# A change to a kernel

A Trainium2 kernel in raw Bass. Each change is traced through the code before it is run; then its result is given, and at the end why.

## The inputs

From the reference program:

~~~python
D_MODEL = 2048
BATCH = 1
SEQ = 512
DEPTH = 2
CHUNK = 64
HEAD_DIM = 64
D_MIX = D_MODEL
A_HEADS = (D_MIX // 2) // HEAD_DIM
A_WIDTH = A_HEADS * HEAD_DIM
A_LEFT_CHUNKS = 8
A_BAND = (A_LEFT_CHUNKS + 1) * CHUNK
MAX_REL_DIST = 128
B_HEADS = (D_MIX - A_WIDTH) // HEAD_DIM
B_WIDTH = B_HEADS * HEAD_DIM
B_KV_HEADS = max(1, B_HEADS // 8)
B_KV_WIDTH = B_KV_HEADS * HEAD_DIM
B_WINDOW = 128
B_BAND_CHUNKS = max(1, B_WINDOW // CHUNK)
B_BAND = B_BAND_CHUNKS * CHUNK
ROPE_THETA = 10000.0
EPS = 1e-6
NEG = -1e30
COL_SIZES = [A_WIDTH, A_WIDTH, A_WIDTH, A_WIDTH, B_WIDTH, B_KV_WIDTH, B_KV_WIDTH, B_WIDTH]
D_IN = sum(COL_SIZES)
SPLITS = [int(v) for v in np.cumsum(COL_SIZES)[:-1]]
kernel_name = "hybrid_chunked_relbias_swa_sink_gated"
_drawn_inputs = setup_inputs
def setup_inputs(seed: int = 0) -> dict:
    key = jax.random.key(seed)
    ks = jax.random.split(key, 8)
    x = jax.random.normal(ks[0], (BATCH, SEQ, D_MODEL), jnp.float32)
    norm_g = 1.0 + 0.02 * jax.random.normal(ks[1], (DEPTH, D_MODEL), jnp.float32)
    w_in = jax.random.normal(ks[2], (DEPTH, D_MODEL, D_IN), jnp.float32) * (D_MODEL ** -0.5)
    a_rel_bias = 0.1 * jax.random.normal(ks[3], (DEPTH, A_HEADS, 2 * MAX_REL_DIST + 1), jnp.float32)
    b_sinks = 0.5 * jax.random.normal(ks[4], (DEPTH, B_HEADS), jnp.float32)
    w_out = jax.random.normal(ks[5], (DEPTH, D_MIX, D_MODEL), jnp.float32) * (D_MIX ** -0.5)
    final_norm_g = 1.0 + 0.02 * jax.random.normal(ks[6], (D_MODEL,), jnp.float32)
    return {"x": x, "norm_g": norm_g, "w_in": w_in, "a_rel_bias": a_rel_bias,
            "b_sinks": b_sinks, "w_out": w_out, "final_norm_g": final_norm_g}
def setup_inputs(seed=0):
    import zlib
    import numpy as np
    out = dict(_drawn_inputs(seed))
    spreads = {}
    factors = {'norm_g': 8.0, 'a_rel_bias': 8.0, 'b_sinks': 8.0, 'final_norm_g': 2.79}
    for name, (base, spread) in spreads.items():
        noise = np.random.default_rng([zlib.crc32(name.encode()), seed]).standard_normal(out[name].shape)
        drawn = base * np.exp(spread * noise) if base else spread * noise
        out[name] = __import__('jax').numpy.asarray(drawn.astype(out[name].dtype))
    for name, factor in factors.items():
        out[name] = (out[name] * factor).astype(out[name].dtype)
    return out
~~~

## The kernel

This version passes the check below. Parts that the changes do not touch are left out, as marked.

~~~python
from contextlib import ExitStack
import numpy as np
import concourse.bass as bass
from concourse import mybir
F32 = mybir.dt.float32
F32R = mybir.dt.float32r
ALU = mybir.AluOpType
ACT = mybir.ActivationFunctionType
P = 128
SEQ = 512
D_MODEL = 2048
DEPTH = 2
# ... lines 13 to 25 left out
PAIRS = A_WIDTH // P
PTS = 4
# ... lines 28 to 37 left out
V_LAYER = PAIRS + 1
ROPES = PAIRS + 1
# ... lines 40 to 42 left out
SUM_END = (OUT_TILES // 2, OUT_TILES // 2 - 1)
SUM_K = 5
CHUNKS = (("s", 0), ("s", 1), ("s", 2), ("s", 3), ("s", 4), ("p", 0), ("p", 1), ("p", 2))
BLOCKS = 7 * P
PLAIN = 4 * P
N_PLAIN = KT // 2 - SUM_K
SUM_PLACES = 3
SUM_TURNS = tuple(len(range(p, SUM_K, SUM_PLACES)) for p in range(SUM_PLACES))
PLAIN_FIRST = (SUM_PLACES * BLOCKS, SUM_PLACES * BLOCKS + PLAIN, SUM_PLACES * BLOCKS - PLAIN)
W11, W12, S3, W22, S1, S2, S4 = range(7)
# ... lines 53 to 59 stand in the diff
IN_FIRST = (0, PLAIN, PLAIN + BLOCKS, PLAIN + 2 * BLOCKS, PLAIN + 3 * BLOCKS)
IN_TURNS = (1, 2, 2, 2, 1)
HI_AHEAD = 3
LO_AHEAD = 2
# ... lines 64 to 69 stand in the diff
PV_A = (8, 14)
HALF_OUT_AT = (8, 14)
SUM_HALVES_AT = (12, 15)
TANH_AT, TURN_V_AT, GATE_AT = 3, 4, 5
HI_Q_AT, LO_Q_AT, HI_K_AT, LO_K_AT = 11, 12, 12, 13
SCORES_B = (2, 5, 8, 11, 15, 18, 21, 24, 28, 31, 34, 37, 41, 44, 47, 50)
TURN_AT = 3
VALUES_AT = 5
TILES_B = (("q", 2), ("q", 3), ("g", 0), ("q", 4), ("q", 5), ("g", 1), ("q", 6), ("q", 7),
           ("g", 2), ("g", 3), ("g", 4), ("g", 5), ("g", 6), ("g", 7))
# ... lines 80 to 92 left out
def trunk(nc, xT, w, rb, sinks, gains, cos, sin, eye, flip, ext, xs, ys, out):
    with ExitStack() as ctx:
# ... lines 95 to 98 left out
        def sem(name):
            return ctx.enter_context(nc.semaphore(name))
# ... lines 101 to 113 left out
        k_st = sb("k_st", [P, 2, 2, SEQ], F32R)
# ... lines 115 to 151 left out
        k_hi2, k_lo2 = k_st[:, 0, :, :], k_st[:, 1, :, :]
# ... lines 153 to 179 left out
        h_sum_lo = sem("h_sum_lo")
# ... lines 181 to 194 left out
        nsink_set = sem("nsink_set")
        acc_done = [sem("acc_done0"), sem("acc_done1")]
        ms_done = sem("ms_done")
        sqrt_done = sem("sqrt_done")
        root_done = sem("root_done")
        spread_done = sem("spread_done")
        rstd_done = sem("rstd_done")
        tanh_done = sem("tanh_done")
        gate_done = sem("gate_done")
        q_hi_done = sem("q_hi_done")
# ... lines 205 to 210 stand in the diff
        v_turned = sem("v_turned")
        v_hi_done = sem("v_hi_done")
        v_done = sem("v_done")
        strips_in = sem("strips_in")
        s_done = sem("s_done")
        biased = sem("biased")
        low_biased = sem("low_biased")
        exp_done = sem("exp_done")
        den_done = sem("den_done")
        rden_done = sem("rden_done")
# ... lines 221 to 256 left out
        def pair_a(L, a):
            return L * (2 * PAIRS) + a
# ... lines 259 to 278 left out
        def chunk(c):
            return slice(c * KC * P, (c + 1) * KC * P)
        def att_a(L, a):
            return pair_a(L, a), L * V_LAYER + a, step_a(L, a)
        def xy_tile(j):
            if isinstance(j, int):
                return xy[:, j, :]
            return xy[:, bass.ds(j, 1), :].rearrange("p o s -> p (o s)")
        def turned_views(pt, ps, e):
            i = e % QT
            first = pt[:, i * P:(i + 1) * P]
            dst = bass.AP(tensor=first.tensor, offset=first.offset,
                          ap=[list(first.ap[0]), [PT_STEP, i + 1], [1, P]])
# ... lines 292 to 299 left out
        def turned_b(n):
            return [(keys, slice(j0 * 256, (j0 + nj) * 256)) for j0, nj, keys in runs(n)]
# ... lines 302 to 310 left out
        def tokens(h):
            return slice(h * SEQ // 2, (h + 1) * SEQ // 2)
# ... lines 313 to 317 left out
        k_f = k_st[:, :, :, :].rearrange("p a h c -> p (a h c)")
        def nth(L, o):
            return sum(SUM_END[l] - SUM_FIRST for l in range(L)) + o - SUM_FIRST
        def place(i):
            kind, n = CHUNKS[i]
            if kind == "s":
                return slice(n % SUM_PLACES * BLOCKS, (n % SUM_PLACES + 1) * BLOCKS)
            return slice(PLAIN_FIRST[n], PLAIN_FIRST[n] + PLAIN)
        def block_of(buf, n, b):
            first = n % SUM_PLACES * BLOCKS + b * P
            return buf[:, first:first + P]
        def y_sum(part, j):
# ... lines 330 to 333 left out
            first = (2048 if i == 3 else 0) + (part * 2 + r) * SEQ
            return buf[:, first:first + SEQ]
# ... lines 336 to 346 left out
        def in_place(i):
            kind, n = IN_CHUNKS[i]
            first = IN_FIRST[IN_PLACE[i]]
            return slice(first, first + (BLOCKS if kind == "s" else PLAIN))
        def in_block(buf, i, b):
            first = IN_FIRST[IN_PLACE[i]] + b * P
            return buf[:, first:first + P]
# ... lines 354 to 358 left out
        def in_passed(eng, L, u, j):
            half, i = divmod(j, 8)
            if i == 7:
                eng.wait_ge(proj_done, tile0(L) + (u * 4) + (2 * half + 3))
            else:
                eng.wait_ge(in_done, L * (IN_PAIRS * 7 + PTS - 1) + (u * 14 + (half * 7 + i + PTS - 14)))
# ... lines 365 to 384 left out
        def carry_wait(eng):
            eng.sem_inc(carried, 1)
        @block.sync
        def _(sp):
# ... lines 389 to 397 left out
            def swap(L, r, tile, src):
                sp.wait_ge(proj_free, tile + 1)
                carry_wait(sp)
                if r:
                    sp.wait_ge(rope_done, L * ROPES + r)
                    carry_wait(sp)
                for i in range(4):
                    sp.dma_start(t_sw[32 * i:32 * i + 32, :], src[32 * (i ^ 1):32 * (i ^ 1) + 32, :]).then_inc(swapped, 16)
            def load_residual(L, j, par):
                with sp.If(L < 1):
                    rows = xT[:, j, :] if isinstance(j, int) else xT[:, bass.ds(j, 1), :].rearrange("p o s -> p (o s)")
# ... lines 409 to 422 left out
            def load_place(l, o, i, lows):
# ... lines 424 to 426 left out
                first = place(i).start
                t, q = divmod(c if kind == "s" else SUM_K + c, PTS)
                sp.dma_start(raw_f[:, first:first + PLAIN], w[n + t][:, q * PLAIN:(q + 1) * PLAIN]
                             ).then_inc((sum_in[c % SUM_PLACES] if kind == "s" else plain_in[c]), 16)
            def load_out(l):
                exchange(l, 1)
                for o in range(SUM_FIRST, SUM_END[l]):
# ... lines 434 to 439 left out
                    for par in range(2):
                        sp.sem_inc(w_in[par], 16)
# ... lines 442 to 453 left out
                else:
                    exchange(l, OUT_TILES // 2 - 1)
            def load_in(T, L, u, j):
                T = T + u * 4
                i = j % 8
                kind, c = IN_CHUNKS[i]
                t, q = divmod(c if kind == "s" else IN_SUM_K + c, PTS)
                first = in_place(i).start
                rows = w_v[bass.ds((T + (j // 8 * 2 + t)) * P, P), q * PLAIN:(q + 1) * PLAIN]
# ... lines 463 to 468 stand in the diff
                sp.dma_start(ys[bass.ds(a * P, P), :], xy[:, Y_STAGE, :]).then_inc(y_kept, 16)
            def load_chunk(n, c):
                sp.dma_start(w_raw[:, n % 2, chunk(c)], w[n][:, chunk(c)]).then_inc(w_first[n][c], 16)
            def load_x(c):
                k, n = X_FIRST[c], X_TILES[c]
                sp.dma_start(xy[:, k:k + n, :], xT[:, k:k + n, :]).then_inc(x_in[c], 16)
            sp.sem_inc(y_kept, 16)
            for c in range(PTS):
                pieces = [i for i in range(len(X_TILES)) if X_FIRST[i] // KC == c]
# ... lines 478 to 490 left out
            for c in range(PTS):
                sp.wait_ge(w_lo_done, c + 1)
                load_chunk(2, c)
            with sp.Fori(0, DEPTH) as L:
                T = tile0(L)
                with sp.If(L > 0):
                    prefetch(T, 0)
                prefetch(T, 1)
                for j in range(4):
# ... lines 500 to 505 stand in the diff
                    for j in range(Y_BEHIND, Y_BEHIND + 16):
# ... lines 507 to 512 stand in the diff
                for j in range(Y_BEHIND, 16):
                    load_in(T, L, PAIRS - 1, j)
                for par in range(2):
                    sp.sem_inc(w_in[par], 32)
                for s in range(2):
# ... lines 518 to 523 stand in the diff
                    sp.dma_start(dst[:, :], src).then_inc(tables_in, 16)
                sp.wait_ge(proj_done, T + (A_SLOTS + 1))
                sp.wait_ge(y_kept, L * (16 * (PAIRS - 2)) + 16 * (PAIRS - 1))
# ... lines 527 to 532 stand in the diff
                for s in range(len(TILES_B)):
                    prefetch(T + (A_SLOTS + 4), s)
                    if s > 0 and TILES_B[s - 1][0] == "q":
                        b = TILES_B[s - 1][1]
                        swap(L, b + 1, queries_tile(T, b), t_queries(b))
                sp.wait_ge(q_done, pair_b(L, PAIRS))
                carry_wait(sp)
                with sp.If(L > 0):
                    sp.wait_ge(x_stored, 16 * OUT_TILES)
                for s in range(2):
# ... lines 543 to 545 left out
                carry_wait(sp)
# ... lines 547 to 559 left out
        def _(pe):
# ... lines 561 to 580 left out
                if count is not None:
                    mm.then_inc(count, 1)
            def wait_bank(T, s):
                pe.wait_ge(proj_free, T + (s - 1))
            def turn_v(v):
                pe.wait_ge(proj_free, v)
                for t in range(QT):
                    mm = pe.transpose(ps_o[0][:, t * P:(t + 1) * P], t_v[:, t * P:(t + 1) * P], eye_sb[:, :])
                mm.then_inc(v_turned, 1)
            def scores_a(g, v, e0, e):
# ... lines 591 to 597 stand in the diff
                dst = score_bank(e)[:, 0:n]
                qs = q_st[:, h, i * P:(i + 1) * P]
                if i == 0:
                    both = score_bank(e)[:, 0:2 * P].rearrange("p (w c) -> p w c", w=2)
                    pe.matmul(both, qs, k_st[:, :, h, 0:P], start=True, stop=True).then_inc(s_done, 1)
                    return
                pe.matmul(dst, qs, k_hi2[:, h, 0:n], start=True, stop=False)
                pe.matmul(dst, qs, k_lo2[:, h, 0:n], start=False, stop=True).then_inc(s_done, 1)
            def turn_a(e0, e):
                i = e % QT
# ... lines 608 to 618 left out
                    pe.wait_ge(o_sum, g * 2 + 1)
                pe.wait_ge(pt_done, e0 + (h + 1) * QT)
                for kt in range(QT):
                    for part in (pt_hi, pt_lo):
                        mm = pe.matmul(ps_o[0][:, kt * P:SEQ], a_v[:, kt, h * P:(h + 1) * P],
                                       part[:, kt * (PT_STEP + P):kt * PT_STEP + SEQ],
                                       start=(kt == 0 and part is pt_hi), stop=(kt == QT - 1 and part is pt_lo))
                mm.then_inc(o_done, 1)
            def scores_b(L, n):
                D = n // E_B
# ... lines 629 to 635 stand in the diff
                        dst = ps_s[j][:, r * 256:(r + 1) * 256].rearrange("p (w c) -> p w c", w=2)[:, :, 0:keys]
                        mm = pe.matmul(dst, q_b[:, r, c, :, :].rearrange("p h c -> p (h c)"),
                                       k_st[:, :, D // 2, (c + 1) * CHUNK - keys:(c + 1) * CHUNK], start=True, stop=True,
                                       skip_group_check=True)
                mm.then_inc(s_done, 1)
            def turn_b(L, n):
                pe.wait_ge(normed, step_b(L, n) + 1)
                pe.wait_ge(pt_done, step_b(L, n) - 1)
                for j, c, keys in blocks(n):
                    for r in range(2):
# ... lines 646 to 648 left out
            def values_b(L, n):
                kv = n // E_B // 2
                if n == 0:
                    pe.wait_ge(v_done, L * V_LAYER + V_LAYER)
# ... lines 653 to 662 left out
            def attend(att, p):
                g, v, e0 = att
# ... lines 665 to 677 left out
            def unit(T, att):
                for s in range(4):
                    if s > 1:
                        wait_bank(T, s)
                    for pt in range(PTS):
                        p = s * PTS + pt
                        attend(att, p)
# ... lines 685 to 687 left out
            def sum_products_in(L, pair, i, n):
# ... lines 689 to 695 left out
                pe.wait_ge(h_sum_lo, (L * IN_SUM_K + H_ORDER.index(n) + 1) * 2)
# ... lines 697 to 700 left out
                for dst, b, hi, lo in products:
                    first = n == 0 and b in (W11, S1)
                    last = n == IN_SUM_K - 1 and dst not in (c11, c12, c21)
                    wh = in_block(hi_f, i, b)
                    pe.matmul(dst, wh, hi, start=first, stop=False, skip_group_check=True)
# ... lines 706 to 708 left out
            def plain_products_in(pair, i, j):
                (c1, c2), _ = in_banks(pair)
                first = in_place(i).start
                for r, dst in enumerate((c1[:, :], c2[:, :])):
                    for k in range(2):
                        row = 2 * IN_SUM_K + 2 * j + k
                        cols = slice(first + (2 * r + k) * P, first + (2 * r + k + 1) * P)
                        last = j == KT // 2 - IN_SUM_K - 1 and k == 1
# ... lines 717 to 723 left out
            def unit_sums(T, L, u, att):
                for p in range(16):
                    attend(att, p)
                    if p == TURN_V_AT:
                        turn_v(T)
                    i = p % 8
                    kind, n = IN_CHUNKS[i]
                    q = pair_in(L, u, p)
                    if i == 0:
                        pe.wait_ge(in_summed, q * 4 + 4)
                    if i == 1:
                        pe.wait_ge(rows_added, q * 2 + (2 * L + 2))
                    pe.wait_ge(w_lo_done, T * PTS + (p + 1))
                    if kind == "s":
                        sum_products_in(L, p // 8, i, n)
                    else:
                        plain_products_in(p // 8, i, n)
# ... lines 741 to 783 left out
            def sum_products(L, o, n):
# ... lines 785 to 795 left out
                for dst, b, hi, lo in products:
                    first = n == 0 and b in (W11, W12, W22, S1)
                    wh = block_of(hi_f, n, b)
                    mm = pe.matmul(dst, wh, hi, start=first, stop=False, skip_group_check=True)
# ... lines 800 to 803 left out
            def plain_products(L, o, i, j):
                (c1, c2), _ = sum_banks(o)
                first = place(i).start
                for r, dst in enumerate((c1[:, :], c2[:, :])):
                    for k in range(2):
                        row = 2 * SUM_K + 2 * j + k
                        cols = slice(first + (2 * r + k) * P, first + (2 * r + k + 1) * P)
# ... lines 811 to 836 left out
            pe.sem_inc(proj_done, 1)
            pe.sem_inc(rows_done, PTS - 1)
# ... lines 839 to 841 left out
            for L in range(DEPTH):
# ... lines 843 to 855 left out
                with pe.Fori(1, PAIRS) as u:
                    unit_sums(T + u * 4, L, u, att_a(L, u - 1))
                pe.wait_ge(in_summed, (L + 1) * (IN_PAIRS * 4) + 4)
                unit(T + A_SLOTS, att_a(L, PAIRS - 1))
# ... lines 860 to 887 left out
        def _(act):
# ... lines 889 to 908 left out
            def hi_q(src_ready, g):
                src_ready()
                for h in range(2):
                    rows = slice(64 * h, 64 * h + 64)
                    dst = q_st[rows, h, :].rearrange("p (t c) -> p t c", t=QT)
                    src = t_q[rows, :].rearrange("p (t c) -> p t c", t=QT)
                    last = copy(dst, src[:, :, ::-1], scale=SCALE)
                last.then_inc(q_hi_done, 1)
            def hi_q_b(L, b, t):
                act.wait_ge(rope_done, L * ROPES + (b + 2))
                for h in range(2):
                    rows = slice(64 * h, 64 * h + 64)
                    last = copy(q_b[rows, b % 2, :, h, :], t[rows, :].rearrange("p (n c) -> p n c", c=CHUNK), scale=SCALE)
                last.then_inc(q_hi_done, 1)
# ... lines 923 to 929 stand in the diff
                if e == QT:
                    act.wait_ge(o_done, g * 2 + 1)
                act.wait_ge(turned, e0 + (e + 1))
                dst, src = turned_views(pt_hi, ps_t[0], e)
                copy(dst, src).then_inc(pt_hi_done, 1)
            def hi_p_b(L, n):
                act.wait_ge(turned, step_b(L, n) + 1)
                for keys, cols in turned_b(n):
                    last = copy(pt_b[0][0:keys, n % 2, cols], ps_t[n % 2][0:keys, cols])
                last.then_inc(pt_hi_done, 1)
# ... lines 940 to 948 left out
            def softmax_b(L, n, other):
# ... lines 950 to 953 left out
                other()
# ... lines 955 to 968 left out
            def half_out_b(L, n):
                act.wait_ge(o_done, out_b(L, n) + 1)
                for h in range(2):
                    last = copy(t_halves(n, slice(64 * h, 64 * h + 64)), out_cols(n, slice(64 - 64 * h, P - 64 * h), h))
# ... lines 973 to 976 left out
            def attend(att, p, tile, other=lambda: None):
                g, v, e0 = att
# ... lines 979 to 982 left out
                if p not in TURN_A:
                    other()
                if p in SCORES_A:
                    exp_a(e0, SCORES_A.index(p))
                if p in TURN_A:
                    other()
                if p in HALF_OUT_AT:
                    half_out(g, HALF_OUT_AT.index(p), tile)
            def attend_b(L, point, other=lambda: None):
# ... lines 992 to 996 left out
                for n in scores:
                    softmax_b(L, n, other)
                if not scores:
                    other()
            def square(L, j, half, par):
                act.wait_ge(x_ready, L * KT + (j + 1))
                act.wait_ge(acc_done[par], L * (KT // 2 - par) + half)
                nc.scalar.activation(sq[par], xy_tile(j), ACT.Square).then_inc(sq_done, 1)
            def scale_h(L, first, last):
                if first == 0:
                    act.wait_ge(h_lo_done, L * KT + KT)
                    if L > 0:
                        act.wait_ge(x_stored, 16 * OUT_TILES)
                for k in h_tiles()[first:last]:
                    nc.scalar.activation(xy[:, k, :], xy[:, k, :], ACT.Copy,
                                         scale=gain_sb[:, L * KT + k:L * KT + k + 1]).then_inc(h_scaled, 1)
            def hi_h_sums(L, m):
                if m == 0:
# ... lines 1015 to 1021 stand in the diff
                for n in range(first, last):
                    act.wait_ge(y_summed, (L * SUM_K + n + 1) * 4)
                    for j in (2 * n, 2 * n + 1):
                        copy(y_sum(0, j), xy[:, j, :]).then_inc(y_sum_hi, 1)
            def hi_place(l, o, i):
                kind, n = CHUNKS[i]
                if kind == "s":
                    act.wait_ge(w_summed, (nth(l, o) * SUM_K + n + 1) * 4)
                else:
                    act.wait_ge(plain_in[n], (nth(l, o) + 1) * 16)
# ... lines 1032 to 1062 left out
            def hi_in(T, L, u, j):
                i = j % 8
                kind, n = IN_CHUNKS[i]
                if kind == "s":
                    act.wait_ge(in_wsum, (pair_in(L, u, j) * IN_SUM_K + (n + 1)) * 4)
                else:
                    act.wait_ge(in_raw[IN_PLACE[i]], raw_count(L, u, j))
                in_passed(act, L, u, j - 4)
                copy(hi_f[:, in_place(i)], raw_f[:, in_place(i)]).then_inc(w_hi_done, 1)
            def hi_next(T, L, c):
                if c == 0:
                    act.wait_ge(w_in[0], T * 8 + 16)
                in_passed(act, L, PAIRS - 1, 12 + c)
                copy(w_hi[:, 0, chunk(c)], w_raw[:, 0, chunk(c)]).then_inc(w_hi_done, 1)
            def copy_p1(L, u, p):
                q = pair_in(L, u, p)
# ... lines 1079 to 1088 stand in the diff
                    if p == HALF_OUT_AT[0]:
                        act.wait_ge(h_sum_lo, (L + 1) * (2 * IN_SUM_K))
# ... lines 1091 to 1096 stand in the diff
                        hi_v_a(att[1])
                    if p % 8 == SUM_AT:
                        copy_p1(L, u, p)
                    if p == HI_Q_AT:
                        hi_q(lambda: act.wait_ge(proj_free, T + 1), g)
                    if p == HI_K_AT:
                        hi_k(lambda: act.wait_ge(proj_free, T + 2))
            def unit(T, L, att, nxt):
                hi_next(T, L, PTS - 1)
                for s in range(4):
                    for pt in range(PTS):
                        p = s * PTS + pt
                        attend(att, p, PAIRS - 1, lambda: split_w(T, s + 1, pt))
                        if p == TANH_AT:
                            gate(T - 2, t_gate)
                        if p == TURN_V_AT:
                            hi_v_a(att[1])
                        duties(T, L, p, nxt)
            def duties(T, L, p, nxt):
                kind, g = nxt
                if kind == "a_first":
                    if p == 12:
                        hi_q(lambda: act.wait_ge(proj_free, T + 1), g)
                        hi_k(lambda: act.wait_ge(proj_free, T + 2))
                if kind == "b":
                    if p == 11:
                        hi_k(lambda: act.wait_ge(rope_done, L * ROPES + 1))
                    if p == 12:
                        hi_q_b(L, 0, t_q)
            def phase_b(L, T, points, split):
                for point in points:
                    if point == 0:
                        hi_q_b(L, 1, t_k)
                    attend_b(L, point, lambda: split(point))
                    if point == 1:
                        hi_v_b(L * V_LAYER + PAIRS)
                    if point in Q_AT:
                        for i in range(2):
                            hi_q_b(L, Q_AT.index(point) * 2 + 2 + i, t_queries(i))
                    if point and point % PTS == 0:
# ... lines 1137 to 1159 left out
            for L in range(DEPTH):
                T = tile0(L)
                load_table(1)
                for c in range(PTS):
# ... lines 1164 to 1169 left out
                    for k in range(c * KC, (c + 1) * KC):
                        if L < 1:
                            if k in X_FIRST:
                                act.wait_ge(x_in[X_FIRST.index(k)], 16)
                                act.sem_inc(x_ready, X_TILES[X_FIRST.index(k)])
# ... lines 1175 to 1186 left out
                act.sem_inc(w_hi_done, PTS)
# ... lines 1188 to 1200 left out
                for s in (2, 3):
                    for pt in range(PTS):
                        p = s * PTS + pt
                        if p == 2 * PTS + 2:
                            root(L)
                        if s == 2:
                            split_w(T, 3, pt)
                        if p in SCALE_AT:
                            scale_h(L, *SCALE_AT[p])
                        if p in H_SUMS_AT:
                            hi_h_sums(L, H_SUMS_AT.index(p))
# ... lines 1212 to 1220 stand in the diff
                parts = (part_done, L * (PTS - 1))
                def hi_y(k):
                    if k == 0:
                        act.wait_ge(y_back, 16 * (L + 1))
                    if k % KC == 0 and k // KC < PTS - 1:
                        act.wait_ge(rows[0], rows[1] + (k // KC + 1))
                    if k == KT - KC:
                        act.wait_ge(proj_done, O + 1)
                    if k in (0, KT - 2, KT - 1):
                        act.wait_ge(y_done, pair_b(L, PAIRS - 1) + {0: -1, KT - 2: 0, KT - 1: 1}[k])
                    copy(act_hi[:, k, :], xy[:, k, :]).then_inc(y_hi_done, 1)
                def hi_ys(first, last):
                    for k in range(first, last):
# ... lines 1234 to 1265 left out
                carry_wait(act)
# ... lines 1267 to 1292 left out
        def _(dve):
# ... lines 1294 to 1306 left out
            def lo_q(g):
                dve.wait_ge(q_hi_done, g + 1)
                for h in range(2):
                    own, other = slice(64 * h, 64 * h + 64), slice(64 - 64 * h, 128 - 64 * h)
                    dst = q_st[other, h, :].rearrange("p (t c) -> p t c", t=QT)
                    hi = q_st[own, h, :].bitcast(F32).rearrange("p (t c) -> p t c", t=QT)
                    src = t_q[own, :].rearrange("p (t c) -> p t c", t=QT)
                    last = low(dst, src[:, :, ::-1], hi, SCALE)
                last.then_inc(q_done, 1)
            def lo_q_b(L, b, t):
                dve.wait_ge(q_hi_done, pair_b(L, b) + 1)
                for h in range(2):
                    own, other = slice(64 * h, 64 * h + 64), slice(64 - 64 * h, 128 - 64 * h)
                    last = low(q_b[other, b % 2, :, h, :], t[own, :].rearrange("p (n c) -> p n c", c=CHUNK),
                               q_b[own, b % 2, :, h, :].bitcast(F32), SCALE)
                last.then_inc(q_done, 1)
            def lo_k(v):
# ... lines 1324 to 1330 stand in the diff
                dve.wait_ge(v_hi_done, v + 1)
                low(a_v[:, :, 64:192].rearrange("p t (r c) -> p t r c", r=2),
                    ps_o[0][:, :].rearrange("p (t r c) -> p t r c", t=QT, r=2),
                    v_st[:, 0:1024].bitcast(F32).rearrange("p (t r c) -> p t r c", t=QT, c=64)[:, :, 0::3, :]
                    ).then_inc(v_done, 1)
            def lo_v_b(v):
                dve.wait_ge(v_hi_done, v + 1)
                src = ps_o[0][:, :].rearrange("p (t g c) -> p g t c", t=QT, g=2)
                hi = v_own[:, :, :, 0:64].bitcast(F32)
                low(v_own[:, :, :, 64:P], src, hi)
                low(v_shift[64:P, :, 1:QT, 64:P], src[0:64, :, 1:QT, :], hi[0:64, :, 1:QT, :])
                low(v_shift[0:64, :, 1:QT, 64:P], src[64:P, :, 0:QT - 1, :], hi[64:P, :, 0:QT - 1, :]).then_inc(v_done, 1)
            def bias_a(v, i0, e0, e):
# ... lines 1344 to 1348 left out
                carry_wait(dve)
                bias = strips[:, e // QT, SEQ - n:SEQ]
                if e % QT == 0:
# ... lines 1352 to 1354 left out
                    carry_wait(dve)
# ... lines 1356 to 1360 left out
            def bias_b(L, n):
# ... lines 1362 to 1364 left out
                carry_wait(dve)
# ... lines 1366 to 1376 left out
            def normalise_b(L, n):
# ... lines 1378 to 1383 left out
                for j0, nj, keys in runs(n):
                    rows = probs[:, n % 2, j0 * 256:(j0 + nj) * 256].rearrange("p (b c) -> p b c", c=P)[:, :, 0:keys]
                    first = rden[:, n % 2, j0 * 2:(j0 + nj) * 2]
                    inverse = bass.AP(tensor=first.tensor, offset=first.offset,
                                      ap=[list(first.ap[0]), [1, nj * 2], [0, keys]])
                    last = nc.vector.tensor_tensor(rows, rows, inverse, ALU.mult)
# ... lines 1390 to 1404 left out
            def sum_halves_b(L, n):
                dve.wait_ge(o_half, out_b(L, n) + 1)
                D, e = divmod(n, E_B)
                for h in range(2):
                    rows = slice(64 * h, 64 * h + 64)
                    y = xy[rows, PAIRS + 2 * D:PAIRS + 2 * D + 2, e * P:(e + 1) * P].rearrange("p r (j c) -> p r j c", j=2)
                    last = nc.vector.tensor_tensor(y, out_cols(n, rows, h), t_halves(n, rows), ALU.add)
                last.then_inc(o_sum, 1)
            def sum_halves(g, h, tile):
                dve.wait_ge(o_half, g * 2 + (h + 1))
                rows = slice(64 * h, 64 * h + 64)
                nc.vector.tensor_tensor(xy[rows, tile, :], ps_o[0][rows, :], xy[rows, tile, :], ALU.add).then_inc(o_sum, 1)
            def xy_rows(rows, j):
                if isinstance(j, int):
# ... lines 1419 to 1437 left out
            def attend(att, p, L, ab, tile, other=lambda: None):
                g, v, e0 = att
                if p in SCORES_A:
                    bias_a(v, L * PAIRS + ab, e0, SCORES_A.index(p))
                other()
# ... lines 1443 to 1460 left out
            def duties(T, L, p, nxt):
                kind, g, v = nxt
                if kind == "a_first":
# ... lines 1464 to 1466 left out
                        take(T, 1, t_k, ps=ps_o[1])
                    if p == 13:
                        lo_q(g)
                        lo_k(v)
                    if p == 14:
                        take(T, 2, t_graw, 0.5, ps=ps_o[0])
                if kind == "b":
                    if p == 4:
                        take(T, 0, t_k)
                    if p == 8:
                        take(T, 1, t_q)
                    if p == 12:
                        lo_k(L * V_LAYER + PAIRS)
                    if p == 12:
                        dve.wait_ge(k_done, L * V_LAYER + V_LAYER)
                        take(T, 2, t_k)
                    if p == 13:
                        lo_q_b(L, 0, t_q)
            def lo_in(T, j):
                dve.wait_ge(w_hi_done, T * PTS + (j + 1))
                i = j % 8
                low(lo_f[:, in_place(i)], raw_f[:, in_place(i)], hi_f[:, in_place(i)].bitcast(F32)).then_inc(w_lo_done, 1)
            def lo_next(T, c):
                dve.wait_ge(w_hi_done, T * PTS + (c + 1))
                low(w_lo[:, 0, chunk(c)], w_raw[:, 0, chunk(c)], w_hi[:, 0, chunk(c)].bitcast(F32)).then_inc(w_lo_done, 1)
# ... lines 1492 to 1518 left out
            def unit_sums(T, L, u, att, ab, g, v, first=False, last=False):
                for p in range(16):
                    def other():
                        if last and p + LO_AHEAD >= 16:
                            lo_next(tile0(L) + A_SLOTS, p + LO_AHEAD - 16)
                        else:
                            lo_in(T, p + LO_AHEAD)
                    if p == 0 and not first:
                        take_pair(T - 4, L, u - 1, 1, GATES_VALUES)
                    if p == 8:
                        take_pair(T, L, u, 0, QUERIES_KEYS)
                    attend(att, p, L, ab, Y_STAGE, other)
                    if p == 0 and not first:
# ... lines 1532 to 1539 stand in the diff
                        gate(att[0])
                    if p % 8 == SUM_AT:
                        sum_of_products_in(L, u, p)
                    if p == LO_Q_AT:
                        lo_q(g)
                    if p == LO_K_AT:
                        lo_k(v)
            def sum_last_h(L):
                n = H_ORDER[0]
                dve.wait_ge(h_scaled, L * (2 * IN_SUM_K) + 2)
# ... lines 1550 to 1558 left out
            def lo_h_sums(L, m):
                if m == 0:
                    dve.wait_ge(presum, L * 2 + 2)
                for i in (2 * m, 2 * m + 1):
                    j = h_tiles()[i]
                    dve.wait_ge(h_sum_hi, L * (2 * IN_SUM_K) + (i + 1))
                    low(h_sum(1, j), xy[:, j, :], h_sum(0, j).bitcast(F32)).then_inc(h_sum_lo, 1)
            def unit(T, L, att, ab, nxt):
                for c in range(LO_AHEAD, PTS - 1):
                    lo_next(T, c)
                for s in range(4):
                    for pt in range(PTS):
                        p = s * PTS + pt
                        def other():
# ... lines 1573 to 1578 left out
                        attend(att, p, L, ab, ab, other)
                        if p == 0:
                            scale_pair(L, PAIRS - 1, 1, GATES_VALUES)
                        if p == TURN_V_AT:
                            lo_v_a(att[1])
                        if p == GATE_AT:
                            gate(att[0])
                        duties(T, L, p, nxt)
                split_w(T, 4, PTS - 1)
            def phase_b(L, T, points, split):
                B = T + (A_SLOTS + 4)
                for point in points:
# ... lines 1591 to 1603 left out
                    if point == 1:
                        lo_v_b(L * V_LAYER + PAIRS)
# ... lines 1606 to 1614 left out
            def residual(L, j, half, par, n):
                dve.wait_ge(proj_done, n + 2)
                dve.wait_ge(res_in[par], (L * (OUT_TILES // 2) + half) * 16 + 16)
# ... lines 1618 to 1620 left out
                dve.sem_inc(proj_free, 1)
# ... lines 1622 to 1664 left out
            def add_products(l, o):
# ... lines 1666 to 1670 left out
                dve.sem_inc(proj_free, 2)
# ... lines 1672 to 1728 left out
            def sum_odd(L, j, half, src=sq[1], count=None):
                dve.wait_ge(sq_done, L * KT + (j + 1) if count is None else count)
                if isinstance(half, int) and half == 0:
                    nc.vector.tensor_copy(acc[1], src).then_inc(acc_done[1], 1)
                else:
                    dve.wait_ge(acc_done[1], L * (KT // 2 - 1) + half)
                    nc.vector.tensor_tensor(acc[1], acc[1], src, ALU.add).then_inc(acc_done[1], 1)
            def invert_root(L):
                dve.wait_ge(sqrt_done, L + 1)
                nc.vector.reciprocal(r_cols[:, :], r_cols[:, :]).then_inc(root_done, 1)
# ... lines 1739 to 1742 left out
            dve.sem_inc(in_summed, 4)
# ... lines 1744 to 1747 left out
            for L in range(DEPTH):
# ... lines 1749 to 1765 left out
                dve.sem_inc(w_lo_done, PTS)
# ... lines 1767 to 1770 left out
                    nc.vector.tensor_copy(ext_sb[:, 0:EXT - REL], far).then_inc(ext_made, 1)
                for pt in range(PTS - 1):
                    split_w(T, 2, pt)
                if L < 1:
                    sums_even_first((0, 2))
                split_w(T, 2, PTS - 1)
                if L < 1:
                    sums_even_first(range(4, KT, 2))
                for s in (2, 3):
                    for pt in range(PTS):
# ... lines 1781 to 1786 stand in the diff
                        if s == 2:
                            split_w(T, 3, pt)
                        elif pt > PTS - 1 - LO_AHEAD:
# ... lines 1790 to 1803 stand in the diff
                    dve.wait_ge(nsink_set, 1)
                if L > 0:
                    nc.vector.memset(strips[64:P, :, SEQ - CHUNK:SEQ], NEG).then_inc(strips_set, 1)
                    dve.wait_ge(strips_set, 1)
                    dve.wait_ge(x_stored, 16 * OUT_TILES)
                    carry_wait(dve)
                unit_sums(T + 4, L, 1, att_a(L, 0), 0, pair_a(L, 1), L * V_LAYER + 1, first=True)
                with dve.Fori(2, PAIRS - 1) as u:
                    unit_sums(T + u * 4, L, u, att_a(L, u - 1), u - 1, pair_a(L, u), L * V_LAYER + u)
                u = PAIRS - 1
                unit_sums(T + u * 4, L, u, att_a(L, u - 1), u - 1, pair_a(L, u), L * V_LAYER + u, last=True)
                unit(T + A_SLOTS, L, att_a(L, PAIRS - 1), PAIRS - 1, ("b", None, None))
                O = T + IN_TILES
                def lo_ys(first, last):
                    for k in range(first, last):
# ... lines 1819 to 1854 left out
                carry_wait(dve)
# ... lines 1856 to 1902 left out
        def _(pool):
            def sum_even(L, j, half, src=sq[0], count=None):
                pool.wait_ge(sq_done, L * KT + (j + 1) if count is None else count)
                if isinstance(half, int) and half == 0:
                    carry_wait(pool)
                    nc.gpsimd.tensor_copy(acc[0], src).then_inc(acc_done[0], 1)
                else:
                    pool.wait_ge(acc_done[0], L * (KT // 2) + half)
                    nc.gpsimd.tensor_tensor(acc[0], acc[0], src, ALU.add).then_inc(acc_done[0], 1)
            def rope(n, src, L, i):
                r = L * ROPES + i
                pool.wait_ge(proj_free, n + 1)
                if i:
                    pool.wait_ge(rope_done, r)
# ... lines 1917 to 1920 left out
                nc.gpsimd.tensor_tensor(src, t_cos, t_sw, ALU.add).then_inc(rope_done, 1)
            def sum_h(L, m):
                n = H_ORDER[m]
                pool.wait_ge(h_scaled, L * (2 * IN_SUM_K) + (2 * m + 2))
                y11, y12 = left_right(xy[:, 2 * n, :])
                y21, y22 = left_right(xy[:, 2 * n + 1, :])
                done = L * (4 * IN_SUM_K - 4) + (m - 1) * 4
# ... lines 1928 to 1934 left out
            def sum_w_in(L, u, j):
                i = j % 8
                n = IN_CHUNKS[i][1]
                done = pair_in(L, u, j) * (4 * IN_SUM_K) + n * 4
# ... lines 1939 to 1949 left out
            with pool.Fori(0, DEPTH) as L:
                for m in range(1, IN_SUM_K):
                    sum_h(L, m)
                with pool.Fori(1, PAIRS) as u:
# ... lines 1954 to 1958 left out
                carry_wait(pool)
# ... lines 1960 to 1965 left out
                with pool.Fori(1, OUT_TILES // 2 - 1) as o:
# ... lines 1967 to 2028 left out
~~~

## The check

Each version is built for the chip and then run in the instruction-level simulator with its race detector on. The run must end, and the outputs must be finite and agree with the reference within bounds. A version can fail by a data race, a semaphore race, a deadlock, NaN or inf, wrong values, a read of memory that it has not written, or a refusal by the build. The simulator fills memory that was never written with NaN and refuses most reads of bytes that still belong to an earlier tile.

## Change 1, to the kernel above

~~~diff
--- before.py
+++ after.py
@@ -53,7 +53,8 @@
 IN_SUM_K = 5
 IN_CHUNKS = (("p", 0), ("s", 0), ("s", 1), ("s", 2), ("s", 3), ("s", 4), ("p", 1), ("p", 2))
 H_ORDER = (4, 0, 1, 2, 3)
-H_SUMS_AT = (10, 11, 12, 14, 15)
+H_SUMS_AT = (10, 11, 13, 14)
+H_SUMS_AFTER = {1: 1, 3: 2, 4: 4}
 SCALE_AT = {8: (0, 5), 9: (5, 7), 10: (7, 2 * IN_SUM_K)}
 IN_PAIRS = 2 * (PAIRS - 1)
 IN_PLACE = (0, 1, 2, 3, 4, 1, 2, 3)
@@ -64,6 +65,7 @@
 Y_STAGE = 6
 Y_BEHIND = 7
 STRIPS_BEHIND = 17
+KEYS_BEHIND = 20
 SUM_AT = 6
 SCORES_A = (0, 1, 3, 4, 6, 7, 9, 10)
 TURN_A = (2, 4, 5, 6, 8, 9, 11, 12)
@@ -205,6 +207,7 @@
         q_done = sem("q_done")
         k_hi_done = sem("k_hi_done")
         k_done = sem("k_done")
+        k_copied = sem("k_copied")
         swapped = sem("swapped")
         rope_cos = sem("rope_cos")
         rope_done = sem("rope_done")
@@ -463,6 +466,12 @@
                 sp.wait_ge(w_lo_done, T * PTS + (j - 3))
                 carry_wait(sp)
                 sp.dma_start(raw_f[:, first:first + PLAIN], rows).then_inc(in_raw[IN_PLACE[i]], 16)
+            def copy_k(v):
+                sp.wait_ge(k_done, v + 1)
+                carry_wait(sp)
+                for h in range(2):
+                    own, other = slice(64 * h, 64 * h + 64), slice(64 - 64 * h, P - 64 * h)
+                    sp.dma_start(k_st[other, :, h, :].bitcast(F32), k_st[own, :, h, :].bitcast(F32)).then_inc(k_copied, 16)
             def keep_y(L, a):
                 sp.wait_ge(y_done, pair_a(L, a) + 1)
                 carry_wait(sp)
@@ -500,6 +509,7 @@
                     load_in(T, L, 1, j)
                 sp.wait_ge(ext_out, 16)
                 load_strips(L, 0)
+                copy_k(L * V_LAYER)
                 for j in range(4, Y_BEHIND):
                     load_in(T, L, 1, j)
                 with sp.Fori(1, PAIRS - 1) as u:
@@ -507,6 +517,8 @@
                         load_in(T, L, u, j)
                         if j == STRIPS_BEHIND:
                             load_strips(L, u)
+                        if j == KEYS_BEHIND:
+                            copy_k(L * V_LAYER + u)
                     for par in range(2):
                         sp.sem_inc(w_in[par], 32)
                     keep_y(L, u - 1)
@@ -518,6 +530,7 @@
                     sp.wait_ge(w_lo_done, (T + A_SLOTS) * PTS + (s - 1))
                     sp.dma_start(w_raw[:, s, :], w_v[bass.ds(T * P + (A_SLOTS + s) * P, P), :]).then_inc(w_in[s], 16)
                 load_strips(L, PAIRS - 1)
+                copy_k(L * V_LAYER + (PAIRS - 1))
                 sp.wait_ge(proj_done, T + A_SLOTS)
                 carry_wait(sp)
                 for dst, src in ((cos_sb, cos), (sin_sb, sin)):
@@ -527,6 +540,8 @@
                 carry_wait(sp)
                 sp.dma_start(xy[:, 0:PAIRS - 2, :], ys.rearrange("(t p) c -> p t c", p=P)).then_inc(y_back, 16)
                 for s in range(4):
+                    if s == 3:
+                        copy_k(L * V_LAYER + PAIRS)
                     prefetch(T + A_SLOTS, s)
                     if s > 0:
                         swap(L, s - 1, T + (A_SLOTS + s - 1), t_q if s == 2 else t_k)
@@ -591,7 +606,7 @@
                 h, i = divmod(e, QT)
                 if e == 0:
                     pe.wait_ge(q_done, g + 1)
-                    pe.wait_ge(k_done, v + 1)
+                    pe.wait_ge(k_copied, (v + 1) * 32)
                 if e >= 2:
                     pe.wait_ge(biased, e0 + (e - 1))
                 n = (i + 1) * P
@@ -629,7 +644,7 @@
                 if n % E_B == 0:
                     pe.wait_ge(q_done, pair_b(L, 2 * D + 2))
                 if n == 0:
-                    pe.wait_ge(k_done, L * V_LAYER + V_LAYER)
+                    pe.wait_ge(k_copied, (L * V_LAYER + V_LAYER) * 32)
                 pe.wait_ge(biased, step_b(L, n))
                 for j, c, keys in blocks(n):
                     for r in range(2):
@@ -923,7 +938,7 @@
             def hi_k(src_ready):
                 src_ready()
                 for h in range(2):
-                    for half in range(2):
+                    for half in (h,):
                         last = copy(k_hi2[64 * half:64 * half + 64, h, :], t_k[64 * h:64 * h + 64, :])
                 last.then_inc(k_hi_done, 1)
             def hi_p(g, e0, e):
@@ -1015,7 +1030,8 @@
                     act.wait_ge(last_summed, (L + 1) * 4)
                 else:
                     act.wait_ge(h_summed, (L * (IN_SUM_K - 1) + m) * 4)
-                    act.wait_ge(h_sum_lo, (L * IN_SUM_K + m) * 2)
+                if m in H_SUMS_AFTER:
+                    act.wait_ge(h_sum_lo, (L * IN_SUM_K + H_SUMS_AFTER[m]) * 2)
                 for j in h_tiles()[2 * m:2 * m + 2]:
                     copy(h_sum(0, j), xy[:, j, :]).then_inc(h_sum_hi, 1)
             def hi_y_sums(L, first, last):
@@ -1079,10 +1095,10 @@
                 in_passed(act, L, u, p // 8 * 8 + 5)
                 act.wait_ge(rows_added, q * 2 + (2 * L + 2))
                 copy(in_w1[:, 0:SEQ // 2], in_banks(p // 8)[1][0][:, 0:SEQ // 2]).then_inc(in_copied, 1)
-            def unit_sums(T, L, u, att, g):
+            def unit_sums(T, L, u, att, g, first=False, last=False):
                 for p in range(16):
                     def other():
-                        if isinstance(u, int) and p + HI_AHEAD >= 16:
+                        if last and p + HI_AHEAD >= 16:
                             hi_next(tile0(L) + A_SLOTS, L, p + HI_AHEAD - 16)
                         else:
                             hi_in(T, L, u, p + HI_AHEAD)
@@ -1091,6 +1107,8 @@
                         act.wait_ge(y_kept, L * (16 * (PAIRS - 2)) + u * 16)
                         carry_wait(act)
                     attend(att, p, Y_STAGE, other)
+                    if p == 1 and first:
+                        hi_h_sums(L, IN_SUM_K - 1)
                     if p == TANH_AT:
                         gate(T - 2, t_gate)
                     if p == TURN_V_AT:
@@ -1212,9 +1230,10 @@
                         if s == 3 and pt > 0:
                             hi_in(T, L, 1, pt - 1)
                         duties(T, L, p, ("a_first", pair_a(L, 0)))
-                with act.Fori(1, PAIRS - 1) as u:
+                unit_sums(T + 4, L, 1, att_a(L, 0), pair_a(L, 1), first=True)
+                with act.Fori(2, PAIRS - 1) as u:
                     unit_sums(T + u * 4, L, u, att_a(L, u - 1), pair_a(L, u))
-                unit_sums(T + (PAIRS - 1) * 4, L, PAIRS - 1, att_a(L, PAIRS - 2), pair_a(L, PAIRS - 1))
+                unit_sums(T + (PAIRS - 1) * 4, L, PAIRS - 1, att_a(L, PAIRS - 2), pair_a(L, PAIRS - 1), last=True)
                 unit(T + A_SLOTS, L, att_a(L, PAIRS - 1), ("b", None))
                 O = T + IN_TILES
                 rows = (rows_done, L * ROWS_LAYER + (PTS - 1))
@@ -1324,7 +1343,7 @@
                 dve.wait_ge(k_hi_done, v + 1)
                 for h in range(2):
                     own = slice(64 * h, 64 * h + 64)
-                    for half in range(2):
+                    for half in (h,):
                         last = low(k_lo2[64 * half:64 * half + 64, h, :], t_k[own, :], k_hi2[own, h, :].bitcast(F32))
                 last.then_inc(k_done, 1)
             def lo_v_a(v):
@@ -1532,8 +1551,8 @@
                         scale_pair(L, u - 1, 1, GATES_VALUES)
                     if p == 8:
                         scale_pair(L, u, 0, QUERIES_KEYS)
-                    if p == 0 and first:
-                        lo_h_sums(L, IN_SUM_K - 1)
+                    if p < 2 and first:
+                        lo_h_sums(L, p + 3)
                     if p == TURN_V_AT:
                         lo_v_a(att[1])
                     if p == GATE_AT:
@@ -1781,6 +1800,8 @@
                         p = s * PTS + pt
                         if p == 2 * PTS + 1:
                             presum_squares(L)
+                        if p == 2 * PTS + 2:
+                            invert_root(L)
                         if p == 3 * PTS:
                             take_rstd(L)
                         duties(T, L, p, ("a_first", pair_a(L, 0), L * V_LAYER))
@@ -1790,14 +1811,13 @@
                             lo_in(T + 4, pt - (PTS - LO_AHEAD))
                         if p == 9:
                             sum_last_h(L)
-                        if p == 2 * PTS + 2:
-                            invert_root(L)
-                        if p in H_SUMS_AT[:-1]:
+                        if p in H_SUMS_AT[:2]:
                             lo_h_sums(L, H_SUMS_AT.index(p))
                 dve.wait_ge(k_done, L * V_LAYER + 1)
                 take(T, 3, t_v, ps=ps_t[1])
                 dve.wait_ge(proj_free, T + 4)
                 dve.sem_inc(rows_added, 2)
+                lo_h_sums(L, 2)
                 if L < 1:
                     dve.wait_ge(const_in, 16 * N_CONST)
                     nc.vector.tensor_scalar(nsink[:, :], psink[:, :], -1.0, None, ALU.mult).then_inc(nsink_set, 1)
~~~

### Trace

**Step 1. The hunks, in order.**
- Constants: `H_SUMS_AT` becomes four points (10, 11, 13, 14). `H_SUMS_AFTER = {1: 1, 3: 2, 4: 4}` and `KEYS_BEHIND = 20` are new.
- Semaphore `k_copied` is new.
- SP: `copy_k(v)` sends two DMAs from `k_st[own, :, h, :]` to `k_st[other, :, h, :]`, 32 counts per key. It is called for v offsets 0, u, PAIRS-1 and PAIRS.
- PE: `scores_a` and `scores_b` wait on `k_copied` in place of `k_done`.
- ACT: `hi_k` writes only partition half h. `hi_h_sums` takes its `h_sum_lo` wait from the table. `unit_sums` gains `first`/`last`, u = 1 is peeled, and m = 4 moves to p = 1 there.
- DVE: `lo_k` writes only half h. `lo_h_sums` runs m = 0, 1 at p = 10, 11, m = 2 after the loop, and m = 3, 4 at p = 0, 1 of the first unit. `invert_root` moves to the start of p = 10.

**Step 2. Are all bytes of `k_st` written before PE reads them?**
For h = 0, ACT writes `k_hi2[0:64, 0, :]` and DVE writes `k_lo2[0:64, 0, :]`. The DMA sends [64, 2, 512] from partitions 0:64 to 64:128 at h = 0. For h = 1 it goes from 64:128 to 0:64. The four quarters are covered, with the same bits the old second copy made. `lo_k` reads `k_hi2[own, h, :]`, which is still written. The DMA operands are both `.bitcast(F32)`, so no dtype cast is asked of a DMA from SP; the Trainium skill's DMA page says a cast needs the GpSimd queue. Partitions stay in dim 0 on both sides.

**Step 3. Counts of `k_copied`.**
With PAIRS = 8, V_LAYER = 9. Each layer copies v = 9L, then 9L+1..9L+6 from `Fori(1, PAIRS - 1)`, then 9L+7 and 9L+8: nine copies. PE waits `(v + 1) * 32`: 32 for the first, 256 for pair 7, 288 for phase b; layer 1 begins at 320. Could early pieces of a later copy fill the count? Copy v+1 waits `k_done` v+2, and the ACT write behind that follows the score results of v, which PE made after seeing 32(v+1). So copies of different keys never overlap, and 32(v+1) means both DMAs have landed.

**Step 4. Overwrites around the DMA.**
Does `copy_k` hit keys PE still reads? The last score point is p = 10, whose `exp_a` stands on ACT before `hi_k` at p = 12 (p = 11 for the group-b key). Then come `k_hi_done`, `lo_k`, `k_done`, SP. The other halves used to be written from the same points by ACT itself, so the DMA is later than a write already safe there. Does the next `hi_k` hit bytes the DMA still reads? PE waits `k_copied`, its scores feed `exp_a`, and `hi_k` follows. Closed by `pe.wait_ge(k_copied, (v + 1) * 32)`. `k_f` reuses these bytes, but its phase lies after `scores_b`, whose n = 0 wait covers the last copy.

**Step 5. SP order, first key.**
`copy_k(9L)` stands after `load_strips(L, 0)` and before `load_in` j = 4..6. It needs DVE's `lo_k` at p = 13. Up to there ACT has asked for `hi_in` j = 0 and DVE for none; j = 0..3 are issued earlier. ACT's p = 12 waits are `proj_free` T+1, T+2 from DVE's takes. Nothing needs j = 4. No cycle.

**Step 6. SP order, middle and last keys.**
In iteration u, `load_in` j = 20 waits `w_lo_done` T*PTS + 17, the low chunk 16 that DVE makes at p = 14 (`p + LO_AHEAD`). `lo_k` is at p = 13, earlier on DVE, so the added wait is practically met on arrival. That chunk needs `hi_in` 16 at ACT p = 13 and `in_passed` 12, all inside unit u; PE's p = 0 of the next unit is not involved. For v = 9L+7, SP has waited for all low chunks of the last unit (DVE p = 13), and `lo_k` is in that same p.
For v = 9L+8 at s == 3: `k_done` comes at p = 12 of `unit`, needing `rope_done` 1, hence swap 0, issued at s = 1. Swap 1, which feeds ACT's `hi_q_b` at p = 12, is issued at s = 2. The tile split at p = 12 is number 4. The opening calls load tile 2 before `prefetch(T, 1)`, so prefetch s brings tile s + 2, and s = 2 has brought tile 4. Swap 2 reads `t_k` taken after `k_done`. It closes.

**Step 7. The h sums, as a schedule.**
ACT p = 10: m = 0 waits `last_summed`, from DVE p = 9. DVE p = 10 does low m = 0, count 2. ACT p = 11: m = 1 waits 2. DVE p = 11: count 4. ACT p = 13: m = 2 has no low wait. ACT p = 14: m = 3 waits 4, met. DVE after the loop: count 6; unit p = 0: count 8. ACT unit p = 1: m = 4 waits 8. DVE p = 1: count 10.
Does DVE p = 0 need ACT p = 1? Its `lo_in` 2 needs `hi_in` 2 from ACT p = 15, and its bias needs PE scores behind `copy_k`. No. DVE p = 1 issues its bias before low m = 4, so ACT's `exp_a` 1, ahead of m = 4, is fed. ACT's `hi_in` 4 needs `in_passed` 0, which PE gives at p = 0 from low chunk 0. PE needs 4, 6, 8, 10, 2 at p = 1..5; all are reached without DVE p = 2.

**Step 8. Are the weaker low waits safe?**
Old m waited for m low pairs. m = 1 and m = 4 keep that. m = 2 drops it, yet ACT's p = 12 `hi_q` waits `proj_free` T+1, from a DVE take queued behind low m = 1 at p = 11; so that order stands. m = 3 now waits for two, not three: it may run beside low m = 2, which reads `xy` tiles 2, 3 and their `h_sum(0, j)`. Where `h_sum` places its tiles is left out, so overlap cannot be shown or excluded. The table's uneven entries fit reuse of freed `xy` tiles, but the printed lines do not prove it.
Tiles 6, 7 (m = 4) are read at p = 1. `Y_STAGE` = 6 is written at p = 8, behind the wait for `(L + 1) * (2 * IN_SUM_K)`.

**Step 9. `invert_root` and the peeled unit.**
`root(L)` is at ACT p = 10 before its split, after `presum_squares` at DVE p = 9. DVE waiting there holds back only its own p = 10 split of tile 3, which products on tile 2 do not need. PE's mean-square lines are left out. `take_rstd` is still at p = 12, later than the inversion.
ACT runs u = 1, then 2..6, then 7 with `last=True`; the test no longer uses `isinstance`, so integer u = 1 does not call `hi_next`. Its `y_kept` wait, 16, is met by `sp.sem_inc(y_kept, 16)`.

**Step 10. Weighing.**
No cycle, lost count or unwritten byte appears. The riskiest new access is the DMA into the other halves of `k_st`, closed by `sp.wait_ge(k_done, v + 1)` before it and the `k_copied` wait after. What remains open is the unprinted `h_sum` placement for m = 3, a possible data race. The forecast is a pass.

Verdict before the run: it passes the check (chance of passing: 80 in 100).

### Result

The version passed the check. It also gave the right result on a Trainium2 chip.

## Why change 1 passed

A near version failed with a semaphore race:

~~~text
SemaphoreRace: SP (I-585) increments semaphore 170:k_copied from 256 to 288 and is not ordered after PE (I-2000)'s wait for it >= 256, which can be met by SP (I-575) (incremented it to 240), SP (I-576) (incremented it to 256) and also by this update: on hardware the wait may pass after either.
~~~

From that version to this one (the hunks that bear on the fault; 4 others are left out):

~~~diff
--- before.py
+++ after.py
@@ -537,10 +537,10 @@
                     sp.dma_start(dst[:, :], src).then_inc(tables_in, 16)
                 sp.wait_ge(proj_done, T + (A_SLOTS + 1))
-                carry_wait(sp)
-                sp.sem_inc(k_copied, 32)
                 sp.wait_ge(y_kept, L * (16 * (PAIRS - 2)) + 16 * (PAIRS - 1))
                 carry_wait(sp)
                 sp.dma_start(xy[:, 0:PAIRS - 2, :], ys.rearrange("(t p) c -> p t c", p=P)).then_inc(y_back, 16)
                 for s in range(4):
+                    if s == 3:
+                        copy_k(L * V_LAYER + PAIRS)
                     prefetch(T + A_SLOTS, s)
                     if s > 0:
@@ -645,5 +645,5 @@
                     pe.wait_ge(q_done, pair_b(L, 2 * D + 2))
                 if n == 0:
-                    pe.wait_ge(k_done, L * V_LAYER + V_LAYER)
+                    pe.wait_ge(k_copied, (L * V_LAYER + V_LAYER) * 32)
                 pe.wait_ge(biased, step_b(L, n))
                 for j, c, keys in blocks(n):
~~~

The most fragile place is the ninth key's pair of increments on `k_copied`. PE's wait for pair 7 is `pe.wait_ge(k_copied, (v + 1) * 32)` with v = 7, so 256; each key adds 32 through two DMAs.

The near version raised the count for the ninth key with a bare `sp.sem_inc(k_copied, 32)`, behind `sp.wait_ge(proj_done, T + (A_SLOTS + 1))`. The message names that update (I-585, 256 to 288) as not ordered after PE's wait for 256 (I-2000). I-575 and I-576, which reach 240 and 256, are likely the two DMAs of key 7. With one of them late, 240 + 32 = 272 would also pass the wait, and PE could read a half not yet copied.

Here the same 32 comes from `copy_k(L * V_LAYER + PAIRS)`, which starts with `sp.wait_ge(k_done, v + 1)`. That wait closes a chain: PE passes 256, its scores feed `exp_a` up to p = 10, ACT's `hi_k` follows at p = 11, then `k_hi_done`, DVE's `lo_k`, `k_done`, SP. The increment to 288 therefore cannot precede PE's wait.

The rule comes from the message. The Trainium skill's DMA page gives the same hazard: two transfers in flight on one semaphore can fill each other's count. Whether the near version would fail on a chip is not run.

The trace in hindsight. Step 3 decided it, with the chain that keeps copies of different keys from overlapping.

Step 9 is false: "holds back only its own p = 10 split of tile 3". A wait in `invert_root` holds back all that follows it on DVE: `lo_h_sums(L, 0)` and `take_rstd` stood behind it before the change too, and the change puts the `duties` call and the split of p = 10 behind it as well. Step 9's `y_kept` wait of 16 is also only that of layer 0; in layer 1 the wait is 112, which the six `keep_y` stores of layer 0 complete.

Step 4 is false in part: the other halves were not written "by ACT itself" alone; DVE's `lo_k` wrote those of `k_lo2`.

Step 8's "a DVE take queued behind low m = 1" rests on left-out lines, as do the `prefetch` numbering in step 6 and the place of `k_f` in step 4. The doubt in step 8 over `h_sum` placement for m = 3 is settled for this check, since the race detector found nothing there. The chip run gave right values but does not prove that order.

To carry over. When several DMAs count on one semaphore, check that each later increment, a bare `sem_inc` used to keep the count included, is ordered after the waits on the lower counts, or after the increments that those waits counted, and name the chain that orders it.
